# A change to a kernel

A Trainium2 kernel in raw Bass. Each change is traced through the code before it is run; then its result is given, and at the end why.

## The inputs

From the reference program:

~~~python
D_MODEL = 1024
BATCH = 1
SEQ = 256
DEPTH = 1
D_MIX = D_MODEL
MLA_HEADS = 8
MLA_NOPE = 64
MLA_ROPE = 32
MLA_V = 64
MLA_Q_RANK = 384
MLA_KV_RANK = 256
ROPE_BASE = 10000.0
MOBA_HEADS = 8
MOBA_HEAD_DIM = 64
MOBA_BLOCK = 256
MOBA_TOPK = 3
Q_BLOCK = 128
D_FF = 2816
FFN_RES = 0.5
EPS = 1e-6
NEG_INF = -1e30
IN_SPLITS = (MLA_Q_RANK, MLA_KV_RANK, MLA_ROPE,
             MOBA_HEADS * MOBA_HEAD_DIM, MOBA_HEADS * MOBA_HEAD_DIM, MOBA_HEADS * MOBA_HEAD_DIM)
D_IN = sum(IN_SPLITS)
D_CAT = MLA_HEADS * MLA_V + MOBA_HEADS * MOBA_HEAD_DIM
DEPTH_2 = 2
CHUNK = 64
N_MIXERS = 4
NORM_EPS = 1e-6
PLE_DIM = 256
SSD_D_INNER = 2 * D_MODEL
SSD_HEAD_DIM = 64
SSD_HEADS = SSD_D_INNER // SSD_HEAD_DIM
SSD_GROUPS = 4
SSD_HEADS_PER_GROUP = SSD_HEADS // SSD_GROUPS
SSD_STATE = 128
SSD_CONV = 4
SSD_CONV_DIM = SSD_D_INNER + 2 * SSD_GROUPS * SSD_STATE
SSD_IN_DIM = SSD_D_INNER + SSD_CONV_DIM + SSD_HEADS
RET_HEADS = 4
RET_QK_DIM = D_MODEL // RET_HEADS
DIFF_HEADS = 8
def setup_inputs(seed=0):
    out = dict(first_inputs(seed))
    for name, value in second_inputs(seed + 1).items():
        if name != "x":
            out[name + "_2"] = value
    return out
def setup_inputs(seed=0):
    import zlib
    import numpy as np
    out = dict(_drawn_inputs(seed))
    spreads = {}
    factors = {'ffn1_norm': 4.05,
     'mix_norm': 4.4,
     'mla_q_norm': 8.0,
     'mla_kv_norm': 8.0,
     'ffn2_norm': 5.013,
     'ffn_norm_2': 5.385,
     'ple_norm_2': 5.606,
     'ret_norm_2': 3.23}
    for name, (base, spread) in spreads.items():
        noise = np.random.default_rng([zlib.crc32(name.encode()), seed]).standard_normal(out[name].shape)
        drawn = base * np.exp(spread * noise) if base else spread * noise
        out[name] = __import__('jax').numpy.asarray(drawn.astype(out[name].dtype))
    for name, factor in factors.items():
        out[name] = (out[name] * factor).astype(out[name].dtype)
    return out
~~~

## The kernel

This version passes the check below. Parts that the changes do not touch are left out, as marked.

~~~python
from contextlib import ExitStack
import numpy as np
import concourse.bass as bass
from concourse import mybir
ALU = mybir.AluOpType
ACT = mybir.ActivationFunctionType
AX_X = mybir.AxisListType.X
F32 = mybir.dt.float32
F32R = mybir.dt.float32r
I32 = mybir.dt.int32
U32 = mybir.dt.uint32
P = 128
S = 256
NT = S // P
D = 1024
KD = D // P
# ... lines 17 to 24 left out
HIGHS = 3
AHEAD = 2
Q_RANK, KV_RANK, ROPE, HALF = 384, 256, 32, 16
NOPE, VD, HD, HEADS = 64, 64, 64, 8
QK = NOPE + ROPE
LATENT = Q_RANK + KV_RANK + ROPE
MOBA = HEADS * HD
SOFT_RING = 3
TRI = 3 * P
DI = 2048
SSD_HEADS, SSD_GROUPS, SSD_P = 32, 4, 64
# ... lines 36 to 38 left out
CONV_DIM = DI + 2 * SSD_GROUPS * P
CONV_PAIRS = CONV_DIM // (2 * P)
# ... lines 41 to 60 left out
(N_FFN1, N_MIX, N_FFN2, N_FINAL1, N_SSD, N_PEER0, N_PLE0, N_RET, N_PEER1, N_PLE1, N_FINAL) = range(11)
T_OF = {n: i for i, n in enumerate((N_FFN1, N_MIX, N_FFN2, N_SSD, N_PEER0, N_PLE0, N_RET, N_PEER1, N_PLE1))}
ROW_OF = {n: i for i, n in enumerate((N_FINAL1, N_PEER0, N_PEER1, N_FINAL))}
H_OF = {N_MIX: 1, N_FFN2: 2, N_FINAL1: 3, N_PEER0: 4, N_PLE0: 5, N_RET: 6, N_PEER1: 7, N_PLE1: 8, N_FINAL: 9}
U_FFN = 3 * PAIRS
U_MIX = 3 + 4 + 2 + 2 + 1 + 4
U_SSD = 1 + CONV_PAIRS + 8 + 8
U_PEER = 1 + 8
U_PLE = 4 + 1
U_RET = 8 + 8 + 8 + 8
A_FFN1 = 0
A_MIX = A_FFN1 + U_FFN
A_FFN2 = A_MIX + U_MIX
A_SSD = A_FFN2 + U_FFN
A_PEER0 = A_SSD + U_SSD
A_PLE0 = A_PEER0 + U_PEER
A_RET = A_PLE0 + U_PLE
A_PEER1 = A_RET + U_RET
A_PLE1 = A_PEER1 + U_PEER
UNITS = A_PLE1 + U_PLE
WHOLE = (A_PEER0, A_PEER1)
# ... lines 82 to 110 left out
def build(nc, x, pos_row, pos_col, consts_d, ret_consts_d, vecs_d, gains_d, gain_cols_d, wide_d, units_d, conv_d, pt_d, uv0, uv1, out):
    with ExitStack() as ctx:
# ... lines 113 to 120 left out
        bank = [ctx.enter_context(nc.psum_tensor(f"bank{i}", [P, BANK], F32)) for i in range(8)]
        h = sb("h", [P, NT, D])
        xn = sb("xn", [P, NT, D])
        xT = (sb("xT_hi", [P, KD, S], F32R),
              sb("xT_lo", [P, KD, S], F32R))
        lw, w_lo = twins("lw", [P, RING, UNIT])
        w_hi = sb("w_hi", [P, HIGHS, UNIT], F32R)
        gain = sb("gain", [P, 2, D])
        gain_col = sb("gain_col", [P, len(T_OF), KD])
        warm = sb("warm", [P, N_FINAL + 3])
        wide = sb("wide", [P, DI])
        consts = sb("consts", [P, C_END])
        vecs = sb("vecs", [P, V_END])
        conv = sb("conv", [P, CONV_DIM // P, 5])
# ... lines 135 to 151 left out
        ARENA = 23808
        arena, arena_rounded = twins("arena", [P, ARENA])
        def region(offsets, name, *dims, place=arena):
            size = int(np.prod(dims))
            at = offsets[0]
            offsets[0] += size
            assert offsets[0] <= ARENA, (name, offsets[0])
            flat = place[:, at:at + size]
            if len(dims) == 1:
                return flat
            letters = "abcd"[:len(dims)]
            return flat.rearrange(f"p ({' '.join(letters)}) -> p {' '.join(letters)}",
                                  **{k: v for k, v in zip(letters[1:], dims[1:])})
        def parts(offsets, name, *dims):
            return [region(offsets, f"{name}_{part}", *dims, place=arena_rounded) for part in ("hi", "lo")]
        at = [0]
        sg = region(at, "sg", 2, 2, S)
        h_full = region(at, "h_full", 2, S)
        hT = parts(at, "hT", 2, 2, S)
        after_ffn = at[0]
# ... lines 172 to 177 stand in the diff
        at_q = at[0]
        q = region(at, "q", NT, HEADS, QK)
        kf = region(at, "kf", NT, HEADS, QK)
        vv = region(at, "vv", NT, HEADS, VD)
        at_k = at[0]
        kT = region(at, "kT", HEADS, S)
        ropes = region(at, "ropes", 4, NT * HEADS * HALF)
# ... lines 185 to 189 left out
        at = [at_k]
        pos_i = region(at, "pos_i", S + NT).bitcast(I32)
        pos_hi_i = region(at, "pos_hi_i", S + NT).bitcast(I32)
# ... lines 193 to 199 stand in the diff
        probT = region(at, "probT", SOFT_RING, TRI)
        cos = sb("cos", [P, NT, HALF])
# ... lines 202 to 207 left out
        psum_of = sb("psum_of", [P, NT, 2 * HEADS])
        rsum = sb("rsum", [P, NT, 2 * HEADS])
        at = [0]
        bc = region(at, "bc", 8, S)
        z = region(at, "z", NT, DI)
        at_xs = at[0]
        xs = region(at, "xs", NT, DI)
        xdt = region(at, "xdt", NT, DI)
        y = region(at, "y", NT, DI)
# ... lines 217 to 223 left out
        dts = region(at, "dts", 10, NT, SSD_HEADS)
        suffix = region(at, "suffix", SSD_HEADS)
        ssd_a = region(at, "ssd_a", SSD_HEADS)
# ... lines 227 to 229 left out
        at = [0]
        rqk = region(at, "rqk", 16, S)
        rqT, rkT = rqk[:, 0:8, :], rqk[:, 8:16, :]
        rv = region(at, "rv", NT, DI)
        rgate = region(at, "rgate", NT, DI)
        ro = region(at, "ro", NT, DI)
# ... lines 236 to 242 left out
        at = [0]
        rows_uv = region(at, "rows_uv", SLOTS, 2 * D)
# ... lines 245 to 251 left out
        at = [0]
        ple_gate = region(at, "ple_gate", NT, D)
        ple_mul = region(at, "ple_mul", NT, D)
# ... lines 255 to 287 left out
        dve_order = sem("dve_order")
# ... lines 289 to 296 left out
        xT_dve = sem("xT_dve")
# ... lines 298 to 325 left out
        p_ready = sem("p_ready")
        pT_done = sem("pT_done")
        pT_ready = sem("pT_ready")
        pv_done = sem("pv_done")
        attn_ready = sem("attn_ready")
# ... lines 331 to 365 left out
        rg_ready = sem("rg_ready")
# ... lines 367 to 460 left out
        def _(act):
            n_act = [0]
            def link(ins):
                n_act[0] += 1
                ins.then_inc(act_order, 1)
                act.wait_ge(act_order, n_act[0])
# ... lines 467 to 469 left out
            def high_part(u, i=0):
                no = SPLIT_NO[u]
                act.wait_ge(lw_loaded[u % RING], i * (12 // RING * 16) + 16 * (u // RING + 1))
                if no >= HIGHS:
                    act.wait_ge(lw_used, i * 12 + (SPLIT_UNITS[no - HIGHS] + 1))
                copy(w_hi[:, no % HIGHS, :], lw[:, u % RING, :]).then_inc(hi_ready, 1)
            def split(last):
                for u in range(units_split[0], min(last, UNITS)):
                    if u not in WHOLE:
                        high_part(u)
                units_split[0] = max(units_split[0], min(last, UNITS))
            def multiplied(n, ahead=AHEAD):
                split(n + ahead)
                act.wait_ge(lw_used, n)
# ... lines 484 to 487 left out
            def norm(n, ahead=0):
# ... lines 489 to 499 left out
                if n in T_OF:
                    for b in range(4):
                        act.wait_ge(turned, 4 * T_OF[n] + b + 1)
# ... lines 503 to 507 left out
            def ffn(f):
# ... lines 509 to 519 left out
                split(first + 4)
                silu(0)
                split(first + 5)
# ... lines 523 to 530 left out
            def attention():
                multiplied(A_MIX + 3)
                copy(u1[:, 0, 0:LATENT // 2], bank[0][:, 0:LATENT // 2])
                copy(u1[:, 0, LATENT // 2:], bank[1][:, 0:LATENT // 2]).then_inc(latent_act, 1)
                for i in range(0, 4, 2):
                    multiplied(A_MIX + 3 + i + 1)
                    copy(mqkT[:, 2 * i:2 * i + 2, :], bank[4 + i][:, :].rearrange("p (k s) -> p k s", s=S)).then_inc(mqk_act, 1)
                split(A_MIX + 9)
# ... lines 539 to 548 left out
                multiplied(A_MIX + 9)
# ... lines 550 to 554 left out
                multiplied(A_MIX + 11)
# ... lines 556 to 558 left out
                multiplied(A_MIX + 12)
                for t in range(NT):
                    for c in range(2):
                        src = bank[(0, 1, 3, 4)[2 * t + c]][:, :].rearrange("p (h c) -> p h c", c=NOPE + VD)
# ... lines 563 to 568 left out
                def exps_of(g):
# ... lines 570 to 573 left out
                    nc.scalar.activation(prob[:, slot, 0:P], sbias[:, slot, 0:P], ACT.Exp, bias=nmax[:, slot, 0:1],
                                         accum_out=psum_of[:, 0, g:g + 1])
                    nc.scalar.activation(prob[:, slot, P:], sbias[:, slot, P:], ACT.Exp, bias=nmax[:, slot, 1:2],
                                         accum_out=psum_of[:, 1, g:g + 1]).then_inc(p_ready, 1)
                def probT_copy(g):
                    act.wait_ge(pT_done, g + 1)
                    if g >= SOFT_RING:
                        act.wait_ge(pv_done, g - SOFT_RING + 1)
                    copy(probT[:, g % SOFT_RING, :], bank[2 + g % 2][:, 0:TRI]).then_inc(pT_ready, 1)
                split(A_MIX + 15)
                for g in range(2 * HEADS + 1):
                    if g < 2 * HEADS:
# ... lines 586 to 588 left out
                for b in range(4):
                    act.wait_ge(catT_done, b + 1)
                    copy(xT[0][:, 2 * b:2 * b + 2, :], bank[b][:, :].rearrange("p (k s) -> p k s", s=S)).then_inc(catT_act, 1)
                split(A_FFN2 + AHEAD)
# ... lines 593 to 595 left out
            def group_turn(m):
                dst = (yT, roT)[m]
                for i in range(8):
                    act.wait_ge(yT_done, 8 * m + i + 1)
                    copy(dst[0][:, 2 * i:2 * i + 2, :], bank[TURN_BANKS[m][i]][:, :].rearrange("p (k s) -> p k s", s=S)).then_inc(yT_act, 1)
                split((A_PEER0, A_PEER1)[m] + 3)
# ... lines 602 to 608 stand in the diff
                nc.scalar.activation(dts[:, 4], dts[:, 3], ACT.Ln).then_inc(dt_log, 1)
                def first_tap(i):
                    multiplied(A_SSD + 1 + i + 1)
# ... lines 612 to 631 left out
                for i in range(CONV_PAIRS + 2):
                    if i < CONV_PAIRS:
                        first_tap(i)
                    if 1 <= i <= CONV_PAIRS:
                        conv_silu(i - 1)
                    if 2 <= i < X_PAIRS + 2:
                        xs_copy(i - 2)
                for c in range(4):
# ... lines 640 to 646 stand in the diff
                def decay_of(i):
                    act.wait_ge(seg_done, i + 1)
# ... lines 649 to 660 left out
                        nc.scalar.activation(xn[:, 0, 0:GROUP], y[:, t, g * GROUP:(g + 1) * GROUP], ACT.Square,
                                             accum_out=gss[:, t, g:g + 1]).then_inc(grp_squared, 1)
# ... lines 663 to 668 stand in the diff
                        group_root(0, g)
                square_root_table(N_FINAL + 1)
# ... lines 671 to 673 left out
            def retention():
                for c in range(4):
                    multiplied(A_RET + 8 + 2 * (c + 1))
                    copy(rv[:, 0, c * BANK:(c + 1) * BANK], bank[4 + 2 * (c % 2)][:, :]).then_inc(rv_act, 1)
                for c in range(4):
                    multiplied(A_RET + 16 + 2 * (c + 1))
                    for t in range(NT):
                        nc.scalar.activation(rgate[:, t, c * BANK:(c + 1) * BANK], bank[2 * (c % 2) + t][:, :], ACT.Silu).then_inc(rg_ready, 1)
                split(A_RET + 24 + HIGHS)
# ... lines 683 to 691 left out
            def peer_keys(layer):
                first = (A_PEER0, A_PEER1)[layer]
# ... lines 694 to 696 left out
            def peer(layer):
                first = (A_PEER0, A_PEER1)[layer]
                def queries(i):
                    multiplied(first + 1 + i + 1, min(AHEAD, max(EARLY_HEADS - i - 1, 0)))
# ... lines 701 to 703 left out
                def scores(i):
                    act.wait_ge(score_done, 8 * layer + i + 1)
                    src = bank[6 + i % 2][:, :].rearrange("p (t k) -> p t k", t=NT)
                    for t in ((slice(0, NT),) if i < 7 else (slice(0, 1), slice(1, 2))):
# ... lines 708 to 717 left out
                def two_rows(row, i, late):
                    for par in range(2):
                        for k in range(TOPK):
                            if (par, k) in late:
                                split(first + 1 + late[par, k] + 1)
# ... lines 723 to 732 left out
                for tile in range(NT):
                    peer_rows(act, tile, two_rows)
                    if tile == 0:
                        split((A_PLE0, A_PLE1)[layer] + HIGHS)
# ... lines 737 to 740 left out
            def ple(layer):
                act.wait_ge(pt_loaded, 16 * (layer + 1))
                copy(pT[0], pt_whole[:, :, :]).then_inc(pT_high, 1)
                for c in range(2):
                    multiplied((A_PLE0, A_PLE1)[layer] + 2 * (c + 1))
                    for t in range(NT):
                        nc.scalar.activation(ple_gate[:, t, c * BANK:(c + 1) * BANK], bank[2 * c + t][:, :], ACT.Sigmoid).then_inc(pg_ready, 1)
                split((A_PLE0, A_PLE1)[layer] + U_PLE + AHEAD)
# ... lines 749 to 756 left out
            norm(N_FFN1, A_FFN1 + AHEAD)
# ... lines 758 to 781 left out
        def _(dve):
            n_dve = [0]
            V = nc.vector
            def link(ins):
                n_dve[0] += 1
                ins.then_inc(dve_order, 1)
                dve.wait_ge(dve_order, n_dve[0])
# ... lines 789 to 794 left out
            def split(last):
                for u in range(units_split[0], min(last, UNITS)):
                    if u not in WHOLE:
                        low_part(u)
                units_split[0] = max(units_split[0], min(last, UNITS))
            def multiplied(n):
                split(n + AHEAD)
                dve.wait_ge(lw_used, n)
# ... lines 803 to 805 left out
            def norm(n, ahead=0):
                for t in range(NT):
                    dve.wait_ge(squared, NT * n + t + 1)
                    V.tensor_scalar(ms[:, t:t + 1], ss[:, t:t + 1], 1.0 / D, EPS, ALU.mult, ALU.add).then_inc(mean_ready, 1)
# ... lines 810 to 820 left out
                if n in T_OF:
                    if n == N_FFN1:
                        dve.wait_ge(gain_col_loaded, 16)
                    for b in range(4):
                        dve.wait_ge(xT_act, 4 * T_OF[n] + b + 1)
# ... lines 826 to 829 left out
                        ins.then_inc(xT_dve, 1)
                if n in T_OF and n in ROW_OF:
# ... lines 832 to 834 left out
                    link(ins)
# ... lines 836 to 844 left out
            def ffn(f):
# ... lines 846 to 864 left out
                split(first + 4)
                hidden(0)
                split(first + 5)
# ... lines 868 to 871 left out
                multiplied(first + U_FFN)
                add_to_h([(4 + 2 * t + c, t, c * BANK) for t in range(NT) for c in range(2)], 0.5)
            def positions():
# ... lines 875 to 877 left out
                link(V.tensor_copy(posf[:, :], pos_i[:, S:]))
                V.tensor_copy(pos_hi[:, :], pos_hi_i[:, :])
                link(V.tensor_scalar(pos_i[:, :], pos_i[:, :], 0xffff, None, ALU.bitwise_and))
                link(V.tensor_copy(pos_lo[:, :], pos_i[:, :]))
                spans = ((0, 0, P), (1, P, S))
                for t, a, n in spans:
                    link(V.tensor_scalar(far[:, a:a + n], pos_hi[:, 0:n], pos_hi[:, S + t:S + t + 1], 65536.0, ALU.subtract, ALU.mult))
                    link(V.scalar_tensor_tensor(dist[:, a:a + n], pos_lo[:, 0:n], pos_lo[:, S + t:S + t + 1], far[:, a:a + n],
                                                ALU.subtract, ALU.add))
                link(V.scalar_tensor_tensor(dist[:, :], dist[:, :], -1.0, dist[:, :], ALU.mult, ALU.max))
                for t in range(NT):
                    link(V.tensor_scalar(ang[:, t, :], inv_freq, posf[:, t:t + 1], None, ALU.mult))
                link(V.tensor_scalar(turns[:, :, :], ang[:, :, :], float(1 / (2 * np.pi)), 12582912.0, ALU.mult, ALU.add))
                link(V.tensor_scalar(turns[:, :, :], turns[:, :, :], -12582912.0, None, ALU.add))
                parts = (6.25, 0.03125, 31.0 / 16384.0)
                for part in parts + (float(2 * np.pi - sum(parts)),):
                    link(V.scalar_tensor_tensor(ang[:, :, :], turns[:, :, :], -part, ang[:, :, :], ALU.mult, ALU.add))
                V.tensor_scalar(ang[:, :, :], ang[:, :, :], 3.1415925, -3.1415925, ALU.min, ALU.max).then_inc(ang_ready, 1)
                dve.wait_ge(sin_ready, 1)
                link(V.tensor_tensor(cos[:, :, :], cos[:, :, :], cos[:, :, :], ALU.mult))
                link(V.tensor_scalar(cos[:, :, :], cos[:, :, :], -2.0, 1.0, ALU.mult, ALU.add))
            def rope(x1, x2, shape):
                n = int(np.prod(shape[1:]))
                if len(shape) == 4:
                    c, s = (a[:, :, :].unsqueeze(2).to_broadcast(shape) for a in (cos, sin))
# ... lines 903 to 909 left out
                link(V.tensor_tensor(tmp[3], x2, c, ALU.mult))
                V.tensor_tensor(x1, tmp[0], tmp[1], ALU.subtract)
                return V.tensor_tensor(x2, tmp[2], tmp[3], ALU.add)
            def attention():
                multiplied(A_MIX + 3)
                V.tensor_copy(u1[:, 1, 0:LATENT // 2], bank[2][:, 0:LATENT // 2])
                V.tensor_copy(u1[:, 1, LATENT // 2:], bank[3][:, 0:LATENT // 2]).then_inc(latent_dve, 1)
                for i in range(1, 4, 2):
                    multiplied(A_MIX + 3 + i + 1)
# ... lines 919 to 923 left out
                link(V.reciprocal(lrs[:, :, :], lrt[:, :, :]))
                dve.wait_ge(vecs_loaded, 16)
                for t in range(NT):
# ... lines 927 to 932 stand in the diff
                kr = Q_RANK + KV_RANK
# ... lines 934 to 947 stand in the diff
                        dve.wait_ge(qkT_act, 4)
                        dve.wait_ge(qkT_dve, 4)
                    if g >= HEADS:
                        bias = nbias[:, g % SOFT_RING, :]
                        link(V.scalar_tensor_tensor(bias, dist[:, :], -(2.0 ** -(g - HEADS + 1)), mask, ALU.mult, ALU.add))
                    dve.wait_ge(s_done, g + 1)
                    if g >= SOFT_RING:
                        dve.wait_ge(p_ready, g - SOFT_RING + 1)
                    scale = float(np.float32(QK ** -0.5)) if g < HEADS else HD ** -0.5
                    slot = g % SOFT_RING
                    V.scalar_tensor_tensor(sbias[:, slot, :], bank[g % 2][:, 0:TRI], scale, bias, ALU.mult, ALU.add).then_inc(s_read, 1)
# ... lines 959 to 973 stand in the diff
                for c in range(2):
                    multiplied(A_FFN2 - 2 * (1 - c))
# ... lines 976 to 979 left out
            def group_norm(m, g, src, gate):
                dve.wait_ge(grp_root, 4 * m + g + 1)
                link(V.reciprocal(grs[:, :, g:g + 1], grt[:, :, g:g + 1]))
                if g == 0:
                    dve.wait_ge(wide_loaded, 16 * (m + 1))
                for t in range(NT):
                    part = src[:, t, g * GROUP:(g + 1) * GROUP]
                    ins = V.scalar_tensor_tensor(part, part, grs[:, t, g:g + 1], wide[:, g * GROUP:(g + 1) * GROUP], ALU.mult, ALU.mult)
                    if gate is not None:
                        link(ins)
                        ins = V.tensor_tensor(part, part, gate[:, t, g * GROUP:(g + 1) * GROUP], ALU.mult)
                    ins.then_inc(grp_ready, 1)
            def group_out(m):
                dst = (yT, roT)[m]
                for i in range(8):
                    dve.wait_ge(yT_act, 8 * m + i + 1)
                    low_of(dst, slice(2 * i, 2 * i + 2), bank[TURN_BANKS[m][i]][:, :]).then_inc(yT_dve, 1)
                for c in range(2):
                    multiplied((A_PEER0, A_PEER1)[m] - 4 * (1 - c))
# ... lines 999 to 1005 stand in the diff
                V.scalar_tensor_tensor(mag, raw, -1.0, raw, ALU.mult, ALU.max).then_inc(dt_abs, 1)
                dve.wait_ge(dt_exp, 1)
                V.tensor_scalar(one, e, 1.0, None, ALU.add).then_inc(dt_one, 1)
                dve.wait_ge(dt_one, 1)
                link(V.scalar_tensor_tensor(rest, one, -1.0, e, ALU.add, ALU.subtract))
                link(V.reciprocal(inv, one))
                link(V.tensor_tensor(rest, rest, inv, ALU.mult))
                dve.wait_ge(dt_log, 1)
                link(V.tensor_tensor(rest, log, rest, ALU.subtract))
                link(V.scalar_tensor_tensor(dt, raw, 0.0, rest, ALU.max, ALU.add))
                V.scalar_tensor_tensor(a, dt, -1.0, ssd_a[:, :].unsqueeze(1).to_broadcast([P, NT, SSD_HEADS]), ALU.mult, ALU.mult).then_inc(a_ready, 1)
                def cums():
                    dve.wait_ge(cum_done, 1)
                    V.tensor_scalar(ncum, bank[7][:, 0:NT * SSD_HEADS].rearrange("p (t h) -> p t h", t=NT), -1.0, None, ALU.mult)
                    V.tensor_copy(suffix[:, :], bank[7][:, 64:96])
                    hi, lo = (a[0:SSD_HEADS] for a in cumT)
                    spans = ((slice(0, S), bank[7][0:SSD_HEADS, P:P + S]), (slice(S, TRI), bank[7][0:SSD_HEADS, 2 * P:P + S]))
                    for to, sums in spans:
                        ins = V.tensor_copy(hi[:, to], sums)
                    link(ins)
# ... lines 1026 to 1030 left out
                for i in range(CONV_PAIRS):
                    split(A_SSD + 1 + i + 1 + AHEAD)
                    dve.wait_ge(conv_first, 2 * (i + 1))
                    for tap in range(1, 4):
# ... lines 1035 to 1039 left out
                        if tap < 3:
                            link(ins)
                    ins.then_inc(conv_done, 1)
                    if i == 2:
                        cums()
                dve.wait_ge(xs_ready, X_PAIRS)
# ... lines 1046 to 1052 stand in the diff
                        dve.wait_ge(skip_ready, NT)
                        dve.wait_ge(z_ready, 8)
                    for t in range(NT):
                        part = y[:, t, g * GROUP:(g + 1) * GROUP]
                        link(V.tensor_tensor(part, bank[2 + 2 * (g % 2) + t][:, :], part, ALU.add))
                        V.tensor_tensor(part, part, z[:, t, g * GROUP:(g + 1) * GROUP], ALU.mult).then_inc(y_gated, 1)
                for i in range(SSD_HEADS):
                    if i == 0:
                        dve.wait_ge(cb_ready, SSD_GROUPS)
                    dve.wait_ge(e_ready, i + 1)
                    if i >= SSD_RING:
# ... lines 1064 to 1069 stand in the diff
                        group_mean(0, g)
                    if g >= 0 and e == 6:
                        group_norm(0, g, y, None)
# ... lines 1073 to 1076 left out
            def retention():
                dve.wait_ge(ret_loaded, 16)
                for i in range(8):
                    multiplied(A_RET + i + 1)
                    src = bank[i % 4][:, :].rearrange("p (e s) -> p e s", s=S)
                    by_cos, by_sin = rot[:, i % 2, 0], rot[:, i % 2, 1]
                    V.tensor_tensor(by_cos, src, ret_cos.unsqueeze(1).to_broadcast([P, 2, S]), ALU.mult)
                    link(V.tensor_tensor(by_sin, src, ret_sin.unsqueeze(1).to_broadcast([P, 2, S]), ALU.mult))
                    dst = (rqT, rkT)[i // 4]
                    V.tensor_tensor(dst[:, 2 * (i % 4), :], by_cos[:, 0, :], by_sin[:, 1, :], ALU.subtract)
                    V.tensor_tensor(dst[:, 2 * (i % 4) + 1, :], by_sin[:, 0, :], by_cos[:, 1, :], ALU.add).then_inc(rotated, 1)
# ... lines 1088 to 1102 stand in the diff
                ret_out(RET_HEADS - 1)
                for i in range(RET_HEADS - 2, RET_HEADS):
                    group_mean(1, i)
# ... lines 1106 to 1111 left out
            def peer(layer):
                first_unit = (A_PEER0, A_PEER1)[layer]
                link(V.memset(score[:, ROWS, :], 0.0))
                split(first_unit + 4)
                dve.wait_ge(score_act, 9 * layer + 1)
                CHOICE = 28
                def pick(row, par):
# ... lines 1119 to 1134 left out
                    step(V.tensor_tensor(cand[:, 0], top_v[:, 0].unsqueeze(2).to_broadcast([P, TOPK, TOPK]),
                                         top_v[:, 1].unsqueeze(1).to_broadcast([P, TOPK, TOPK]), ALU.add))
# ... lines 1137 to 1155 left out
                    for c in range(2):
                        step(V.tensor_tensor(hot[:, c], sel_f[:, c].unsqueeze(2).to_broadcast([P, TOPK, TOPK]),
                                             iota.unsqueeze(1).to_broadcast([P, TOPK, TOPK]), ALU.is_equal))
                    yield 23
                    for c in range(2):
                        step(V.tensor_tensor(hot[:, c], hot[:, c], top_f[:, c].unsqueeze(1).to_broadcast([P, TOPK, TOPK]), ALU.mult))
# ... lines 1162 to 1167 left out
                def weigh(row, par):
                    dve.wait_ge(exp_ready, row + (layer * (ROWS + 1) + 1))
                    V.reciprocal(exp_inv[:, :], exp_sum[:, :]).then_inc(top_order, 1)
# ... lines 1171 to 1182 left out
                def two_rows(first, i, late):
                    tile = first // PEER_HEADS
                    for par in range(2):
# ... lines 1186 to 1190 left out
                        for k in range(TOPK):
# ... lines 1192 to 1195 left out
                            V.scalar_tensor_tensor(rows_uv[:, slot, 0:D], rows_uv[:, slot, 0:D], 1.0, xn[:, tile, :], ALU.mult, ALU.mult,
# ... lines 1197 to 1247 left out
        def _(pe):
# ... lines 1249 to 1292 left out
            def rows(outs, src, kts, width):
                K, at_k = sum(kts), 0
                for n in kts:
                    w = [a[:, 0:n * width].rearrange("p (k n) -> p k n", n=width) for a in next_unit()]
                    for k in range(n):
                        arrived(at_k + k)
                        for o, t, a, b in outs:
                            ins = product(o, both(src, ALL, at_k + k, slice(t * P, (t + 1) * P)), both(w, ALL, k, slice(a, b)),
                                          at_k + k == 0, at_k + k == K - 1)
                    at_k += n
                    ins.then_inc(lw_used, 1)
                arriving[0] = None
            def ffn(f):
                first = (A_FFN1, A_FFN2)[f]
                def gate_up(u, j, i=0):
                    for g in range(2):
                        w = [a.rearrange("p (k n) -> p k n", k=KD) for a in next_unit(u + g, i)]
                        for ft in range(2):
                            for k in range(KD):
                                if ft == 0:
                                    arrived(k)
                                ins = product(bank[2 * (j % 2) + ft][:, g * S:(g + 1) * S], both(w, ALL, k, slice(ft * P, (ft + 1) * P)),
                                              both(xT, ALL, k, ALL), k == 0, k == KD - 1)
                        arriving[0] = None
                        ins.then_inc(lw_used, 1)
                def down(u, j, i=0):
                    w = [a.rearrange("p (e n) -> p e n", e=2) for a in next_unit(u, i)]
                    pe.wait_ge(hT_ready, i * 4 + (PAIRS * f + j + 1))
                    for ft in range(2):
                        for t in range(NT):
                            for c in range(2):
                                ins = product(bank[4 + 2 * t + c][:, :], both(hT, ALL, j % 2, ft, slice(t * P, (t + 1) * P)),
                                              both(w, ALL, ft, slice(c * BANK, (c + 1) * BANK)), j == 0 and ft == 0, True, skip_group_check=True)
# ... lines 1326 to 1334 left out
            def attention():
                half = LATENT // 2
                rows([(bank[2 * t + c][:, 0:half], t, c * half, (c + 1) * half) for t in range(NT) for c in range(2)],
                     xT, (3, 3, 2), LATENT)
                for i in range(4):
                    turned_pair(halves(bank[4 + i]), xT)
                pe.wait_ge(latent_act, 1)
                pe.wait_ge(latent_dve, 1)
                rows([(bank[t][:, :], t, 0, BANK) for t in range(NT)], xT, (4, 4), BANK)
# ... lines 1344 to 1354 left out
                rows([(bank[(5, 6, 7, 2)[2 * t + c]][:, 0:4 * QK], t, c * 4 * QK, (c + 1) * 4 * QK) for t in range(NT) for c in range(2)],
                     both(cT, ALL, slice(0, 3)), (2, 1), HEADS * QK)
                pe.wait_ge(mv_act, 2)
                rows([(bank[(0, 1, 3, 4)[2 * t + c]][:, :], t, c * BANK, (c + 1) * BANK) for t in range(NT) for c in range(2)],
                     both(cT, ALL, slice(3, 5)), (2,), D)
# ... lines 1360 to 1370 left out
                def operands(g):
                    if g < HEADS:
                        return qT[0:QK, g], kT[0:QK, g]
                    a, b = 64 * (g % 2), 64 * (g % 2) + 64
                    return mqkT[a:b, (g - HEADS) // 2], mqkT[a:b, 4 + (g - HEADS) // 2]
# ... lines 1376 to 1381 left out
                def turn(g):
                    pe.wait_ge(p_ready, g + 1)
# ... lines 1384 to 1388 left out
                def values(g):
                    pe.wait_ge(pT_ready, g + 1)
                    m, e = g // HEADS, g % HEADS
                    v = [(vv[:, t, e, :], mv[:, t, e * HD:(e + 1) * HD])[m] for t in range(NT)]
                    o = [bank[4 + 2 * m + t][:, e * VD:(e + 1) * VD] for t in range(NT)]
                    mm(o[0], probT[:, g % SOFT_RING, 0:P], v[0], True, True)
                    mm(o[1], probT[:, g % SOFT_RING, P:2 * P], v[0], True, False)
                    mm(o[1], probT[:, g % SOFT_RING, 2 * P:], v[1], False, True).then_inc(pv_done, 1)
                for g in range(2 * HEADS + 3):
                    if g < 2 * HEADS:
                        scores(g)
                    if 2 <= g < 2 * HEADS + 2:
# ... lines 1401 to 1408 stand in the diff
                    ins.then_inc(catT_done, 1)
                arriving[0] = (catT_dve, 0)
                for c in range(2):
                    rows([(bank[4 + 2 * c + t][:, :], t, 0, BANK) for t in range(NT)], xT, (4, 4), BANK)
            def group_out(m, src, srcT):
# ... lines 1414 to 1421 left out
                for c in range(2):
                    if c == 0:
# ... lines 1424 to 1431 stand in the diff
                    for t in range(NT):
                        mm(bank[7][:, t * SSD_HEADS:(t + 1) * SSD_HEADS], tri, a[:, t, :], True, True)
                    mm(bank[7][:, 64:96], stri, a[:, 0, :], True, True)
                    for t in range(NT):
                        ins = mm(bank[7][0:SSD_HEADS, (t + 1) * P:(t + 2) * P], a[:, t, :], tri, True, True)
# ... lines 1437 to 1445 left out
                    ins.then_inc(xs_done, 1)
                for i in range(CONV_PAIRS):
# ... lines 1448 to 1454 stand in the diff
                pe.wait_ge(conv_done, CONV_PAIRS)
                for c in range(4):
                    if c >= 2:
                        pe.wait_ge(z_ready, 2 * (c - 1))
                    rows([(bank[2 * (c % 2) + t][:, :], t, 0, BANK) for t in range(NT)], xT, (4, 4), BANK)
                pe.wait_ge(conv_act, CONV_PAIRS)
# ... lines 1461 to 1469 left out
                def segments(i):
# ... lines 1471 to 1473 left out
                    head = one_hot[0:SSD_HEADS, i:i + 1].to_broadcast([SSD_HEADS, P])
                    for part in range(2):
                        mm(o[:, 0:TRI], head, cumT[part][0:SSD_HEADS, :], part == 0, False)
                    mm(o[:, :].rearrange("p (a c) -> p a c", c=S)[:, :, 0:P], one_hot, later.unsqueeze(1).to_broadcast([P, 2, P]),
# ... lines 1478 to 1489 left out
                for i in range(SSD_HEADS + 2):
                    if i < SSD_HEADS:
# ... lines 1492 to 1495 left out
            def retention():
                for i in range(8):
                    if i >= 4:
                        pe.wait_ge(rotated, i - 3)
                    turned_pair(halves(bank[i % 4]), xT)
                for c in range(4):
# ... lines 1502 to 1504 left out
                    rows([(bank[4 + 2 * (c % 2) + t][:, :], t, 0, BANK) for t in range(NT)], xT, (4, 4), BANK)
                pe.wait_ge(rotated, 8)
                for c in range(4):
                    if c >= 2:
                        pe.wait_ge(rg_ready, 2 * (c - 1))
                    rows([(bank[2 * (c % 2) + t][:, :], t, 0, BANK) for t in range(NT)], xT, (4, 4), BANK)
# ... lines 1511 to 1520 left out
                def outputs(i):
                    pe.wait_ge(rsd_ready, i + 1)
                    if i == 1:
                        pe.wait_ge(rg_ready, 8)
# ... lines 1525 to 1542 left out
            def peer(layer):
                pe.wait_ge(lw_used, (A_PEER0, A_PEER1)[layer] + 1)
# ... lines 1545 to 1553 left out
                for i in range(EARLY_HEADS):
                    turned_pair(halves(bank[4 + i % 2]), xT)
                    scores(i)
                def two_rows(row, i, late):
                    tile = row // PEER_HEADS
                    for par in range(2):
                        for k in range(TOPK):
                            if (par, k) in late:
                                turned_pair(halves(bank[4 + late[par, k] % 2]), xT)
                            pe.wait_ge(diag_ready, i * (2 * TOPK) + ((layer * ROWS + row + par) * TOPK + k + 1))
                            for c in range(2):
                                ins = mm(bank[2 * tile + c][:, :], diag[:, k % DIAGS, :], rows_uv[:, k % SLOTS, D + c * BANK:D + (c + 1) * BANK],
# ... lines 1566 to 1573 left out
            def ple(layer):
                for c in range(2):
                    rows([(bank[2 * c + t][:, :], t, 0, BANK) for t in range(NT)], xT, (4, 4), BANK)
                pe.wait_ge(pT_low, layer + 1)
                rows([(bank[4 + 2 * c + t][:, :], t, c * BANK, (c + 1) * BANK) for c in range(2) for t in range(NT)], pT, (2,), D)
# ... lines 1579 to 1585 left out
            norm(N_SSD)
# ... lines 1587 to 1607 left out
def kernel(**inputs):
# ... lines 1609 to 1612 left out
    def add(w, first, last, step, kts):
        units.extend(blocks(w, first, last, step, kts))
    def peer_units(layer):
        units.append(v["peer_keys_2"][layer].transpose(3, 0, 1, 2).reshape(P, -1))
        add(v["peer_w_q_2"][layer], 0, 2 * PEER_HEADS * KEYS, 2 * P, (KD,))
    def ple_units(layer):
        add(v["ple_gate_2"][layer], 0, D, BANK, (4, 4))
        add(v["ple_proj_2"][layer], 0, D, D, (2,))
    def ffn_units(n):
        gate, up, down = (v[f"ffn{n}_w_{g}"][0] for g in ("gate", "up", "down"))
        for j in range(PAIRS + 1):
            if j < PAIRS:
                add(gate[:, 2 * P * j:2 * P * (j + 1)], 0, 2 * P, 2 * P, (KD,))
                add(up[:, 2 * P * j:2 * P * (j + 1)], 0, 2 * P, 2 * P, (KD,))
            if j >= 1:
                add(down[2 * P * (j - 1):2 * P * j], 0, D, D, (2,))
    w_in, ssd_in, ret_in = v["w_in"][0], v["ssd_w_in_2"][0], v["ret_w_in_2"][0]
    ffn_units(1)
    add(w_in, 0, LATENT, LATENT, (3, 3, 2))
    add(w_in, LATENT, LATENT + 2 * MOBA, 2 * P, (KD,))
    add(w_in, LATENT + 2 * MOBA, LATENT + 3 * MOBA, BANK, (4, 4))
    add(v["mla_w_uq"][0], 0, HEADS * QK, HEADS * QK, (2, 1))
# ... lines 1635 to 1642 stand in the diff
    ple_units(0)
    add(ret_in, 0, 2 * D, 2 * P, (KD,))
    add(ret_in, 2 * D, 2 * D + DI, BANK, (4, 4))
    add(ret_in, 2 * D + DI, 2 * D + 2 * DI, BANK, (4, 4))
    add(v["ret_w_out_2"][0], 0, D, BANK, (4, 4, 4, 4))
# ... lines 1648 to 1651 left out
    arrays = {
# ... lines 1653 to 1659 left out
        "gain_cols": np.stack([v["ffn1_norm"][0], v["mix_norm"][0], v["ffn2_norm"][0], mix[0], ffn[0], ple[0],
                               mix[1], ffn[1], ple[1]]).reshape(-1, KD, P).transpose(2, 0, 1),
# ... lines 1662 to 1671 left out
    out = nc.dram_tensor("out", (S, D), F32, kind="ExternalOutput").ap()
    build(nc, *args, out)
    r = run_bass_kernel_spmd(nc, [arrays], core_ids=[0])
    return r.results[0]["out"].reshape(1, S, D)
~~~

## The check

Each version is built for the chip and then run in the instruction-level simulator with its race detector on. The run must end, and the outputs must be finite and agree with the reference within bounds. A version can fail by a data race, a semaphore race, a deadlock, NaN or inf, wrong values, a read of memory that it has not written, or a refusal by the build. The simulator fills memory that was never written with NaN and refuses most reads of bytes that still belong to an earlier tile.

## Change 1, to the kernel above

~~~diff
--- before.py
+++ after.py
@@ -172,6 +172,7 @@
         u1 = region(at, "u1", NT, LATENT)
         cn = region(at, "cn", NT, Q_RANK + KV_RANK)
         qT = arena[:, after_ffn:after_ffn + HEADS * S].rearrange("p (h s) -> p h s", s=S)
+        attn = region([at[0]], "attn", NT, D)
         cT = parts(at, "cT", 5, S)
         mqkT = region(at, "mqkT", 8, S)
         mv = region(at, "mv", NT, MOBA)
@@ -193,7 +194,6 @@
         pos_hi = region(at, "pos_hi", S + NT)
         pos_lo = region(at, "pos_lo", S + NT)
         at = [at_soft]
-        attn = arena[:, at_q:at_q + NT * D].rearrange("p (t n) -> p t n", t=NT)
         nbias = region([at_q], "nbias", SOFT_RING, TRI)
         sbias = region(at, "sbias", SOFT_RING, TRI)
         prob = region(at, "prob", SOFT_RING, TRI)
@@ -602,7 +602,7 @@
             def ssd():
                 act.wait_ge(vecs_loaded, 16)
                 nc.scalar.activation(ssd_a[:, :], vecs[:, V_ALOG:V_ALOG + SSD_HEADS], ACT.Exp)
-                split(A_SSD + 1 + AHEAD)
+                split(A_SSD + 2 + AHEAD)
                 act.wait_ge(dt_abs, 1)
                 nc.scalar.activation(dts[:, 2], dts[:, 1], ACT.Exp, scale=-1.0).then_inc(dt_exp, 1)
                 act.wait_ge(dt_one, 1)
@@ -640,7 +640,6 @@
                     multiplied(A_SSD + 1 + CONV_PAIRS + 2 * (c + 1))
                     for t in range(NT):
                         nc.scalar.activation(z[:, t, c * BANK:(c + 1) * BANK], bank[2 * (c % 2) + t][:, :], ACT.Silu).then_inc(z_ready, 1)
-                split(A_SSD + 1 + CONV_PAIRS + 8 + HIGHS)
                 for g in range(SSD_GROUPS):
                     act.wait_ge(cb_done, g + 1)
                     copy(cb[:, g, :], bank[4 + g][:, 0:TRI]).then_inc(cb_ready, 1)
@@ -663,6 +662,8 @@
                 for i in range(SSD_HEADS):
                     decay_of(i)
                     g, e = i // HEADS_OF_GROUP - 1, i % HEADS_OF_GROUP
+                    if i < HIGHS:
+                        split(A_PEER0 - 8 + i + 1)
                     if g >= 0 and e == 4:
                         squares(g)
                     if g >= 0 and e == 5:
@@ -927,6 +928,7 @@
                     V.scalar_tensor_tensor(cn[:, t, 0:Q_RANK], u1[:, t, 0:Q_RANK], lrs[:, 0, t:t + 1], vecs[:, V_QN:V_QN + Q_RANK], ALU.mult, ALU.mult)
                     V.scalar_tensor_tensor(cn[:, t, Q_RANK:], u1[:, t, Q_RANK:Q_RANK + KV_RANK], lrs[:, 1, t:t + 1],
                                            vecs[:, V_KVN:V_KVN + KV_RANK], ALU.mult, ALU.mult).then_inc(lat_normed, 1)
+                split(A_MIX + 11)
                 for i, n in enumerate((2, 2, 1)):
                     dve.wait_ge(cT_act, i + 1)
                     low_of(cT, slice(2 * i, 2 * i + n), bank[2 + i][:, 0:n * S]).then_inc(cT_dve, 1)
@@ -934,14 +936,24 @@
                 link(rope(u1[:, :, kr:kr + HALF], u1[:, :, kr + HALF:], [P, NT, HALF]))
                 for t in range(NT):
                     V.tensor_copy(kf[:, t, :, NOPE:], u1[:, t, kr:].unsqueeze(1).to_broadcast([P, HEADS, ROPE])).then_inc(k_built, 1)
-                split(A_MIX + 12)
+                split(A_MIX + 13)
                 dve.wait_ge(q_act, 4)
                 rope(q[:, :, :, NOPE:NOPE + HALF], q[:, :, :, NOPE + HALF:], [P, NT, HEADS, HALF]).then_inc(q_roped, 1)
                 for i in range(1, 8, 2):
                     dve.wait_ge(qkT_done, i + 1)
                     dst = (qT, kT)[i // 4]
                     V.tensor_copy(dst[0:QK, 2 * (i % 4):2 * (i % 4) + 2, :], bank[i][0:QK, :].rearrange("p (h s) -> p h s", s=S)).then_inc(qkT_dve, 1)
-                split(A_MIX + 15)
+                split(A_MIX + 14)
+                def normalise(m):
+                    heads = slice(m * HEADS, (m + 1) * HEADS)
+                    dve.wait_ge(p_ready, (m + 1) * HEADS)
+                    link(V.reciprocal(rsum[:, :, heads], psum_of[:, :, heads]))
+                    dve.wait_ge(pv_done, (m + 1) * HEADS)
+                    for t in range(NT):
+                        V.tensor_tensor(attn[:, t, m * MOBA:(m + 1) * MOBA].rearrange("p (h c) -> p h c", c=VD),
+                                        bank[4 + 2 * m + t][:, :].rearrange("p (h c) -> p h c", c=VD),
+                                        rsum[:, t, heads].unsqueeze(2).to_broadcast([P, HEADS, VD]),
+                                        ALU.mult).then_inc(attn_ready, 1)
                 for g in range(2 * HEADS):
                     bias = mask
                     if g == 0:
@@ -959,15 +971,11 @@
                     dve.wait_ge(s_read, g + 1)
                     V.tensor_reduce(nmax[:, slot, 0:1], sbias[:, slot, 0:P], AX_X, ALU.max, negate=True)
                     V.tensor_reduce(nmax[:, slot, 1:2], sbias[:, slot, P:], AX_X, ALU.max, negate=True).then_inc(max_ready, 1)
-                dve.wait_ge(p_ready, 2 * HEADS)
-                link(V.reciprocal(rsum[:, :, :], psum_of[:, :, :]))
-                dve.wait_ge(pv_done, 2 * HEADS)
-                for m in range(2):
-                    for t in range(NT):
-                        V.tensor_tensor(attn[:, t, m * MOBA:(m + 1) * MOBA].rearrange("p (h c) -> p h c", c=VD),
-                                        bank[4 + 2 * m + t][:, :].rearrange("p (h c) -> p h c", c=VD),
-                                        rsum[:, t, m * HEADS:(m + 1) * HEADS].unsqueeze(2).to_broadcast([P, HEADS, VD]),
-                                        ALU.mult).then_inc(attn_ready, 1)
+                    if g == HEADS + 4:
+                        normalise(0)
+                    if g == HEADS + 6:
+                        split(A_MIX + 15)
+                normalise(1)
                 for b in range(4):
                     dve.wait_ge(catT_act, b + 1)
                     low_of(xT, slice(2 * b, 2 * b + 2), bank[b][:, :]).then_inc(catT_dve, 1)
@@ -999,7 +1007,7 @@
                     add_to_h([(2 * c + t, t, c * BANK) for t in range(NT)], last=c == 1)
             def ssd():
                 raw, mag, e, one, log, rest, inv, dt, ncum, a = (dts[:, i] for i in range(10))
-                multiplied(A_SSD + 1)
+                multiplied(A_SSD + 2)
                 dve.wait_ge(vecs_loaded, 16)
                 for t in range(NT):
                     link(V.tensor_tensor(raw[:, t, :], bank[6 + t][:, 0:SSD_HEADS], vecs[:, V_DTB:V_DTB + SSD_HEADS], ALU.add))
@@ -1046,7 +1054,7 @@
                 for t in range(NT):
                     V.tensor_tensor(xdt[:, t, :].rearrange("p (h c) -> p h c", c=SSD_P), xs[:, t, :].rearrange("p (h c) -> p h c", c=SSD_P),
                                     dt[:, t, :].unsqueeze(2).to_broadcast([P, SSD_HEADS, SSD_P]), ALU.mult).then_inc(xdt_ready, 1)
-                split(A_SSD + 1 + CONV_PAIRS + 8 + HIGHS)
+                split(A_PEER0 - 8)
                 def gate_y(g):
                     dve.wait_ge(w_used, HEADS_OF_GROUP * (g + 1))
                     if g == 0:
@@ -1064,6 +1072,8 @@
                         dve.wait_ge(w_used, i - SSD_RING + 1)
                     V.tensor_tensor(ww[:, i % SSD_RING, :], ee[:, i % SSD_RING, :], cb[:, i // HEADS_OF_GROUP, :], ALU.mult).then_inc(w_ready, 1)
                     g, e = i // HEADS_OF_GROUP - 1, i % HEADS_OF_GROUP
+                    if 1 <= i <= HIGHS:
+                        split(A_PEER0 - 8 + i)
                     if g >= 0 and e == 3:
                         gate_y(g)
                     if g >= 0 and e == 5:
@@ -1088,15 +1098,18 @@
                 for c in range(4):
                     multiplied(A_RET + 8 + 2 * (c + 1))
                     V.tensor_copy(rv[:, 1, c * BANK:(c + 1) * BANK], bank[5 + 2 * (c % 2)][:, :]).then_inc(rv_dve, 1)
-                split(A_RET + 24 + HIGHS)
-                dve.wait_ge(rg_ready, 8)
+                split(A_RET + 24)
                 for i in range(RET_HEADS):
                     dve.wait_ge(rs_done, i + 1)
                     if i >= 2:
                         dve.wait_ge(ro_done, i - 1)
                     V.tensor_tensor(rsd[:, i % 2, :], bank[4 + i % 2][:, 0:TRI], decay[:, i, :], ALU.mult).then_inc(rsd_ready, 1)
+                    if i < HIGHS:
+                        split(A_RET + 24 + i + 1)
                     if i >= 1:
                         ret_out(i - 1)
+                    if i == 2:
+                        dve.wait_ge(rg_ready, 8)
                     if i >= 2:
                         group_mean(1, i - 2)
                         group_norm(1, i - 2, ro, rgate)
@@ -1401,8 +1414,9 @@
                         turn(g - 2)
                     if g >= 3:
                         values(g - 3)
-                pe.wait_ge(attn_ready, 4)
                 for b in range(4):
+                    if b % 2 == 0:
+                        pe.wait_ge(attn_ready, b + 2)
                     for k in range(2):
                         for t in range(NT):
                             ins = nc.tensor.transpose(bank[b][:, k * S + t * P:k * S + (t + 1) * P], attn[:, t, (2 * b + k) * P:(2 * b + k + 1) * P], ident)
@@ -1424,8 +1438,6 @@
                         arriving[0] = (yT_dve, 8 * m)
                     rows([(bank[2 * c + t][:, :], t, 0, BANK) for t in range(NT)], srcT, (4, 4, 4, 4), BANK)
             def ssd():
-                pe.wait_ge(xT_dve, 4 * (T_OF[N_SSD] + 1))
-                rows([(bank[6 + t][:, 0:SSD_HEADS], t, 0, SSD_HEADS) for t in range(NT)], xT, (8,), SSD_HEADS)
                 def cums():
                     pe.wait_ge(a_ready, 1)
                     a = dts[:, 9]
@@ -1448,7 +1460,9 @@
                     if i >= 4:
                         pe.wait_ge(conv_done, i - 3)
                     turned_pair(halves(bank[i % 4]), xT)
-                    if i == 2:
+                    if i == 0:
+                        rows([(bank[6 + t][:, 0:SSD_HEADS], t, 0, SSD_HEADS) for t in range(NT)], xT, (8,), SSD_HEADS)
+                    if i == 4:
                         cums()
                     if 2 <= i < X_PAIRS + 2:
                         xs_turn(i - 2)
@@ -1635,8 +1649,9 @@
     add(v["mla_w_ukv"][0], 0, D, D, (2,))
     add(v["w_out"][0], 0, D, BANK, (4, 4))
     ffn_units(2)
+    add(ssd_in, DI, DI + 2 * P, 2 * P, (KD,))
     add(ssd_in, DI + CONV_DIM, DI + CONV_DIM + SSD_HEADS, SSD_HEADS, (KD,))
-    add(ssd_in, DI, DI + CONV_DIM, 2 * P, (KD,))
+    add(ssd_in, DI + 2 * P, DI + CONV_DIM, 2 * P, (KD,))
     add(ssd_in, 0, DI, BANK, (4, 4))
     add(v["ssd_w_out_2"][0], 0, D, BANK, (4, 4, 4, 4))
     peer_units(0)
~~~

### Trace

1. The hunks, in order.
 - `attn` moves from `at_q` to the offset after `cn`.
 - ACT `ssd`: the first split becomes `A_SSD + 2 + AHEAD`. The split after `z` goes, and single splits appear in the head loop for `i < HIGHS`.
 - DVE `attention`: splits become 11, 13, 14 and 15 (the last at `g == HEADS + 6`). `normalise(m)` replaces the final block and runs at g = 12 and after the loop.
 - DVE `ssd`: `multiplied(A_SSD + 2)`, `split(A_PEER0 - 8)`, then splits at i = 1..3.
 - DVE `retention`: `split(A_RET + 24)`, splits at i = 0..2, and the `rg_ready` wait moves to i = 2.
 - PE `attention`: the `attn_ready` wait becomes 2 at b = 0 and 4 at b = 2.
 - PE `ssd`: the dt product moves after pair 0, its `xT_dve` wait goes, and `cums` moves from i = 2 to i = 4.
 - Host: conv pair 0 comes before the dt unit.

2. `attn` placement. `sg` is 1024 floats, `h_full` 512 and `hT` 2048, so `after_ffn` = 3584. `u1` is 1344 and `cn` 1280, so `attn` starts at 6208 and takes 2048, ending at 8256. `region([at[0]], ...)` uses a fresh list, so `at` does not advance. `cT` then starts at 6208 with 2 × 1280 = 2560 floats. `attn` lies wholly inside `cT`; `mqkT` starts at 8768. `qT` spans 3584..5632 and is not touched. `nbias` stays at `at_q`, so it no longer shares bytes with `attn`, which matters because `nbias` is still being written at g = 13..15.

3. Can the early write of `attn` hit `cT` while it is being read? The last printed readers are the uq and ukv `rows`. PE issues them before `scores(0)`. `normalise(0)` waits `pv_done >= 8`, an increment on a later matmul, and the Trainium skill's TensorE page says matmuls start and complete in program order. ACT and DVE writes of `cT` precede those reads. Closed by `dve.wait_ge(pv_done, (m + 1) * HEADS)`.

4. Can `normalise(0)` block for ever? At g = 12 DVE has supplied `s_read` and `max_ready` up to 13. `pv_done` = 8 comes from `values(7)` at PE trip 10, which needs at most `scores(10)`, `turn(8)` (`p_ready` 9) and `pT_ready` 8. None of these needs DVE trip 13. It closes.

5. `normalise(0)` operands. The reciprocal reads `psum_of[:, :, 0:8]`. ACT may be writing columns 12 and up, which are disjoint, and `p_ready >= 8` covers both `accum_out` writes. The linked reciprocal completes before the multiply. The multiply reads banks 4 and 5, one PSUM input. PE is then writing banks 6 and 7 for m = 1 and 0 to 3 for scores and turns, so no bank is shared.

6. PE transposes. b = 0, 1 read columns 0..511, exactly m = 0, for both t. `attn_ready >= 2` is the two increments of `normalise(0)`; the third cannot come earlier, since DVE issues m = 1 later. b = 2, 3 wait for 4. The wait for 4 had also protected banks 0 and 1 from DVE's score reads. Is that lost? Before b = 0, PE ran `values(15)`, which waits `pT_ready >= 16`. ACT's copy of 15 follows `pT_done` 16, which follows `p_ready` 16 and therefore the `sbias` of 15, made by the bank 1 read. Bank 0's last read, g = 14, is earlier still. The copies out of banks 2 and 3 are also finished. ACT's `catT` copies and DVE's `low_of` keep their own waits. Closed.

7. Attention splits. Units are latent 0-2, mqk 3-6, mv 7-8, uq 9-10, ukv 11, out 12-15. DVE `split(A_MIX + 11)` needs ACT's high parts of 9 and 10, gated by use of 6 and 7. ACT makes them in `multiplied(A_MIX + 9)` before its own wait, and PE uses unit 7 before the uq product. The `lat_normed` increments stand before the new split, so ACT can get its `cT` copies. `split(A_MIX + 13)` needs high 12, gated by use of 9; PE needs for that `cT_dve` and low 9, both earlier on DVE. Unit 13 waits for use of 10. Unit 14 is high-split by ACT before its loop, so DVE's split at g = 14 finds it in reach. The out rows use 12 first, already low. No cycle is visible; lines 539-554 are left out.

8. SSD order on both sides. Host: pair 0, dt, pairs 1..11, `z`, out: 1 + 1 + 11 + 8 + 8 = 29 = `U_SSD`. PE: `turned_pair` at i = 0, then `rows` with `(8,)` and width 32, then pairs. They agree. ACT's `first_tap(i)` waits for `A_SSD + i + 2`, which covers pair i for every i. DVE's `multiplied(A_SSD + 2)` covers dt before it reads banks 6 and 7.

9. Removed `xT_dve` wait. Pair 0 now reads `xT` first. `norm(N_SSD)` on PE and the body of `turned_pair` are left out; retention also begins with a bare `turned_pair`, and `arriving[0]` with `arrived` is the visible mechanism. Whether `turned_pair` calls `arrived` is not printed, so no fault can rest on it. By the time dt runs, pair 0 has consumed all eight k, so all of `xT` was present.

10. First SSD waits. ACT `split(A_SSD + 4)` makes high 3, gated by use of unit 0. PE's unit 0 needs high 0 and low 0, both earlier in their queues. DVE `split(A_SSD + 4)` then passes, PE does dt, and DVE reaches `dt_abs`. No cycle.

11. `cums` at i = 4. DVE after trip i = 2 has given `conv_done` 3 and split to `A_SSD + 6`, then waits `cum_done`. PE trip 4 needs `conv_done` 1, unit `A_SSD + 5` (the last one split), and `a_ready`. Is one unit missing? `A_SSD + 1 + 2 + 1 + 2` = `A_SSD + 6`, an exclusive bound, so unit 5 is in. Its high part comes from `first_tap(2)`, gated by use of unit 2. PE trips 2 and 3 run `xs_turn(0)` and `(1)`, needing conv activations of pairs 0 and 1, hence `conv_done` 1 and 2, both given before DVE's wait. It just fits. One trip later would have needed unit 6.

12. Bank 7: PE's `cums` waits `a_ready`, after DVE read raw dt from 6 and 7. The banks of `xs_turn` are left out. Its trips 0 and 1 now precede `cums`, and are reached only after pair 0's convolution, which DVE does after reading raw. A clash would need them in bank 7, which nothing printed shows.

13. Head-loop splits. `A_PEER0 - 8` = `A_SSD + 21`. ACT's last `multiplied(A_SSD + 21)` already split 21 and 22, so only i = 2 adds 23, gated by use of 20, long done. DVE does 21, 22, 23 at i = 1, 2, 3; at i = 3 ACT has passed trip 2. `split(A_PEER0 - 8)` still gives PE units 15..20. PE needs 21 only after the heads.

14. Retention. `split(A_RET + 24)` covers the gate units 16..23. ACT's highs of 24 and 25 come in its last `multiplied`, and 26 after the gate loop; none needs `rsd`. Who relied on `rg_ready`? `group_norm(1, 0, ro, rgate)` is at i = 2, after the moved wait. `outputs(1)` on PE waits `rg_ready >= 8` itself, so `ret_out(0)` and `ret_out(1)` read banks PE owned. `rs_done` places DVE after all of PE's gate matmuls. `ret_out`'s body is left out, but its printed role is on `ro`, apart from `rgate`. Closed.

15. Weighing. No count, bank or byte range was found broken. The riskiest new access is the early `attn` write over `cT`, closed by `pv_done >= 8`; the tightest wait is `cums` at i = 4, closed by the `A_SSD + 6` split. What remains is in omitted lines (`turned_pair`, `xs_turn`). The forecast is a pass.

Verdict before the run: it passes the check (chance of passing: 87 in 100).

### Result

The version passed the check.

## Why change 1 passed

A near version failed with a data race:

~~~text
RaceCondition: Single-core race (core 0)
WRITE(arena) without proper synchronization with prior op WRITE(arena) which is DVE instruction #222, but this WRITE is only synchronized with DVE instructions through #221.
Prior Instruction I-3211 : DVE TensorTensor wait:S[pv_done]>=8 out=[dt.float32@arena_set+11840:[[23808, 128], [1, 512]]] in=[dt.float32@bank4_set:[[512, 128], [1, 512]], dt.float32@rsum_set:[[32, 128], [1, 8], [0, 64]]] op=AluOpType.mult  update:S[attn_ready]++1
[cut]
~~~

From that version to this one:

~~~diff
--- before.py
+++ after.py
@@ -173,4 +173,5 @@
         cn = region(at, "cn", NT, Q_RANK + KV_RANK)
         qT = arena[:, after_ffn:after_ffn + HEADS * S].rearrange("p (h s) -> p h s", s=S)
+        attn = region([at[0]], "attn", NT, D)
         cT = parts(at, "cT", 5, S)
         mqkT = region(at, "mqkT", 8, S)
@@ -194,5 +195,4 @@
         pos_lo = region(at, "pos_lo", S + NT)
         at = [at_soft]
-        attn = arena[:, at_q:at_q + NT * D].rearrange("p (t n) -> p t n", t=NT)
         nbias = region([at_q], "nbias", SOFT_RING, TRI)
         sbias = region(at, "sbias", SOFT_RING, TRI)
~~~

The real risk is that `normalise(0)` now writes `attn` at g = 12, while DVE still builds `nbias` for g = 13, 14 and 15. `nbias = region([at_q], "nbias", SOFT_RING, TRI)` spans 11840..12992. The line that keeps them apart is `attn = region([at[0]], "attn", NT, D)`, which puts `attn` at 6208..8256, inside `cT`. The `cT` bytes are free by then, because `dve.wait_ge(pv_done, (m + 1) * HEADS)` follows the products that read them.

The near version kept `attn` at `at_q` = 3584 + 1344 + 1280 + 2560 + 2048 + 1024 = 11840. The message's prior write is `arena_set+11840`, 512 wide, from bank4: the m = 0, t = 0 multiply over 11840..12352. The later write is cut from the message. It is likely the bias of g = 13, slot 1, 12224..12608, which shares 12224..12352. Nothing waits for the multiply before it.

The rule comes from the message: a DVE write over bytes of an earlier DVE write must be synchronised with it, and program order did not count. A wait alone would not have saved the near version, since the biases would overwrite normalised heads before PE transposes them (not run). In the kernel before the change the multiplies ran after the loop, behind `p_ready` 16, so the sharing was harmless.

On a chip. No chip run of this version is shown, and a pass in the simulator leaves that open.

The trace in hindsight. The forecast was right. Step 2 decided it: it saw that `nbias` no longer shares bytes with `attn` and is still written at g = 13..15; step 3 closed the new overlap with `cT`. Step 15 ranked that overlap as riskiest, though the near run failed on `nbias`.

Step 5 is false in "columns 12 and up": at g = 12 DVE has waited only for `p_ready` 10, so ACT may be writing from column 10, still outside 0..7. Step 14 claims too much in "so ret_out(0) and ret_out(1) read banks PE owned": the printed wait is under `if i == 1` and does not cover `outputs(0)`.

Steps 7, 9, 12 and 14 leaned on left-out lines; the pass settles, for the simulator, the `xT_dve` wait and the banks of `xs_turn`.

To carry over. When a write is moved from after a loop into it, list every buffer that shares its bytes and that later trips still write, and check both the overlap and the last reader of the new home.
